# A change to a kernel

A Trainium2 kernel in raw Bass. Each change is traced through the code before it is run; then its result is given, and at the end why.

## The inputs

From the reference program:

~~~python
D_MODEL = 1024
BATCH = 1
SEQ = 1024
DEPTH = 1
GRID_W = 64
CTX_LEN = 256
D_SSD = D_MODEL
SSD_HEADDIM = 64
SSD_HEADS = D_SSD // SSD_HEADDIM
SSD_GROUPS = 4
SSD_HEADS_PER_GROUP = SSD_HEADS // SSD_GROUPS
SSD_STATE = 128
CONV_W = 5
CHUNK = 128
CONV_DIM = D_SSD + 2 * SSD_GROUPS * SSD_STATE
D_FOURIER = D_MODEL // 2
FOURIER_GROUPS = 4
FOURIER_CH = D_FOURIER // FOURIER_GROUPS
D_MIX = D_SSD + D_FOURIER
D_PROJ = D_SSD + CONV_DIM + 2 * SSD_HEADS + D_FOURIER
N_EXPERT_GROUPS = 4
EXPERTS_PER_GROUP = 8
N_EXPERTS = N_EXPERT_GROUPS * EXPERTS_PER_GROUP
TOP_K_INNER = 2
D_EXPERT = D_MODEL // 2
EXPERT_BLOCK = 128
EPS = 1e-6
SSM_WIDTH = D_MODEL // 2
SSM_GROUP_CH = 16
SSM_GROUPS = SSM_WIDTH // SSM_GROUP_CH
SSM_STATE = 64
SGU_WIDTH = D_MODEL // 2
SGU_HEADS = 8
SGU_HEAD_DIM = SGU_WIDTH // SGU_HEADS
SGU_CHUNK = 128
IN_WIDTH = SSM_WIDTH + 2 * SGU_WIDTH
N_GROUPS = 4
N_EXPERTS_2 = N_GROUPS * EXPERTS_PER_GROUP
TOP_K = 2
D_FF_EXPERT = D_MODEL // 2
def setup_inputs(seed=0):
    out = dict(first_inputs(seed))
    for name, value in second_inputs(seed + 1).items():
        if name != "x":
            out[name + "_2"] = value
    return out
def setup_inputs(seed=0):
    import zlib
    import numpy as np
    out = dict(_drawn_inputs(seed))
    spreads = {}
    factors = {}
    for name, (base, spread) in spreads.items():
        noise = np.random.default_rng([zlib.crc32(name.encode()), seed]).standard_normal(out[name].shape)
        drawn = base * np.exp(spread * noise) if base else spread * noise
        out[name] = jnp.asarray(drawn.astype(out[name].dtype))
    for name, factor in factors.items():
        out[name] = (out[name] * factor).astype(out[name].dtype)
    return out
~~~

## The kernel

This version passes the check below. Parts that the changes do not touch are left out, as marked.

~~~python
import math
from contextlib import ExitStack
import concourse.bass as bass
from concourse import mybir
P = 128
D = 1024
SEQ = 1024
T = SEQ // P
J = D // P
N_EXPERTS = 32
# ... lines 11 to 16 stand in the diff
TINY = 1e-37
POOL_DMA_SEMAPHORES = 9
PAD = 4 * SEQ
F32 = mybir.dt.float32
F32R = mybir.dt.float32r
I32 = mybir.dt.int32
U32 = mybir.dt.uint32
ALU = mybir.AluOpType
ACT = mybir.ActivationFunctionType
AX = mybir.AxisListType
def bc(ap, n, axis):
    wide = ap.unsqueeze(axis)
    shape = list(wide.shape)
    shape[axis] = n
    return wide.broadcast_to(shape)
def moe_phase(nc, tag, x_in, mod, norm_w, w_rg, b_rg, w_re, b_re, w_gate, w_up, w_down, yrows, pool_dma, keep):
    xr_dram = nc.dram_tensor(f"{tag}_xr", (SEQ, D), F32, kind="Internal").ap()
    blk_dram = nc.dram_tensor(f"{tag}_blk", (1, 4 * NPAIR), I32, kind="Internal").ap()
    x_t = x_in.rearrange("(t p) d -> t p d", p=P)
    xr_t = xr_dram.rearrange("(t p) d -> t p d", p=P)
    NE, NG = w_gate.shape[0], w_re.shape[0]
    EG = NE // NG
    NF = w_gate.shape[2]
# ... lines 40 to 45 stand in the diff
        def sem(name):
            return ctx.enter_context(nc.semaphore(f"{tag}_{name}"))
        def kept(name, shape, dt=F32):
            return keep.enter_context(nc.sbuf_tensor(f"{tag}_{name}", shape, dt))
        X, ident = kept("X", [P, T, D]), kept("ident", [P, P])
        gate1, gate2, ss, rstd = (kept(n, [P, T]) for n in ("gate1", "gate2", "ss", "rstd"))
        pos1, pos2 = kept("pos1", [P, T], I32), kept("pos2", [P, T], I32)
        NB = NPAIR + 2
        NHI = NB * PAIR // SB
        WF = J // 2 * NF
        idx_a, idx_b = (sb(n, [P, NB], I32) for n in ("idxa", "idxb"))
        idx_w, first = sb("idxw", [P, NB], I32), sb("first", [P, 1], I32)
# ... lines 58 to 62 left out
        wide.append(w_down.rearrange("e (p c) d -> (e p) (c d)", c=JF))
# ... lines 64 to 67 left out
        with ExitStack() as c2:
            def sb2(name, shape, dt=F32):
                return c2.enter_context(nc.sbuf_tensor(f"{tag}_{name}", shape, dt))
# ... lines 71 to 86 left out
            iota_p = sb2("iota_p", [P, 1])
            tokf = sb2("tokf", [P, T])
            iota_s = sb2("iota_s", [P, NHI])
# ... lines 90 to 111 left out
            nbig, nsml = sb2("nbig", [P, NE]), sb2("nsml", [P, NE])
            thr = sb2("thr", [P, NE])
            onese = sb2("onese", [P, NE])
            bend, send = sb2("bend", [P, NE]), sb2("send", [P, NE])
            bst, sst = sb2("bst", [P, NE]), sb2("sst", [P, NE])
            sbase, bbase = sb2("sbase", [P, NE]), sb2("bbase", [P, NE])
            half, npair, over, gain = (sb2(n, [P, 1]) for n in ("half", "npair", "over", "gain"))
            slot = sb2("slot", [P, T, NE])
            place = sb2("place", [P, T, NE])
            pr = sb2("pr", [P, T, NE])
            posf = sb2("posf", [P, T])
            early = sb2("early", [P, NE])
# ... lines 124 to 130 stand in the diff
            ps_l = ps2("ps_l", [P, T, 64])
            ps_q = ps2("ps_q", [P, 2, 512])
            ps_r, ps_c = (ps_q[:, 0, h * T * NE:(h + 1) * T * NE].rearrange("p (t e) -> p t e", e=NE) for h in range(2))
            ps_f = ps_q[:, 1, 0:2 * NB].rearrange("p (c i) -> p c i", c=2)
            ps_e = ps_q[:, 0, 0:NB]
            s_x = [sem(f"x{i}") for i in range(T)]
            s_par = sem("par")
            s_wr, s_br, s_wrc = sem("wr"), sem("br"), sem("wrc")
            s_sh = sem("sh")
            s_const = sem("const")
            s_sq = sem("sq")
            s_var = sem("var")
# ... lines 143 to 159 left out
            with nc.Block() as block:
                @block.sync
                def _(sp):
# ... lines 163 to 168 left out
                            sp.dma_start(shrow[:, :], mod[3 * D:4 * D].partition_broadcast(P)).then_inc(s_sh, 16)
                        if t == 3:
                            sp.dma_start(wrg[:, :, :], w_rg.rearrange("(p j) g -> p j g", j=J)).then_inc(s_wr, 16)
                            sp.dma_start(wre[:, :, :, :], w_re.rearrange("g (p j) e -> p g j e", j=J)).then_inc(s_wr, 16)
                    sp.dma_start(br[:, 0:NG], b_rg.partition_broadcast(P)).then_inc(s_br, 16)
                    sp.dma_start(br[:, NG:NG + NE], b_re.rearrange("g e -> (g e)").partition_broadcast(P)).then_inc(s_br, 16)
                    for t in range(T):
                        sp.wait_ge(s_xs, t + 1)
                        sp.dma_start(xr_t[t], xs[:, t % RXS, :]).then_inc(s_sr[t % RXS], 16)
                    for p in range(6):
                        sp.dma_start(w_b[p][:, :], piece_b(1, p)).then_inc(s_wb[p], 16)
                    for r in range(RXS):
# ... lines 181 to 186 stand in the diff
                                   allow_small_or_imprecise_dtypes=True).then_inc(s_const, 1)
                    nc.gpsimd.iota(tokf[:, :], [[P, T]], base=-PAD, channel_multiplier=1,
                                   allow_small_or_imprecise_dtypes=True).then_inc(s_const, 1)
                    nc.gpsimd.iota(iota_s[:, :], [[1, NHI]], base=0, channel_multiplier=0,
                                   allow_small_or_imprecise_dtypes=True).then_inc(s_const, 1)
                    nc.gpsimd.memset(ones[:, :], 1.0).then_inc(s_const, 1)
                    pool.wait_ge(s_const, 5)
                    nc.gpsimd.affine_select(out=SU[:, :], in_=ones[:, :], compare_op=ALU.is_gt, fill=0.0, base=0,
                                            pattern=[[1, P]], channel_multiplier=-1).then_inc(s_const, 1)
                    nc.gpsimd.affine_select(out=ident[:, :], in_=ones[:, :], compare_op=ALU.is_equal, fill=0.0,
                                            base=0, pattern=[[1, P]], channel_multiplier=-1).then_inc(s_const, 1)
                    pool.wait_ge(s_wr, 32)
# ... lines 199 to 302 left out
                def _(v):
                    n = [0]
                    def link(ins):
                        n[0] += 1
                        ins.then_inc(s_d, 1)
                        v.wait_ge(s_d, n[0])
# ... lines 309 to 364 left out
                    link(nc.vector.tensor_reduce(sg[:, :], eg[:, :, :], AX.X, ALU.add))
# ... lines 366 to 374 left out
                    link(nc.vector.tensor_scalar(nbig[:, :], cnt[:, :], 1.0 / P, (P - 1.0) / P - 0.5 + 0.5 / P, ALU.mult, ALU.add))
                    link(nc.vector.tensor_scalar(nbig[:, :], nbig[:, :], ROUND, None, ALU.add))
                    link(nc.vector.tensor_scalar(nbig[:, :], nbig[:, :], -ROUND, None, ALU.add))
                    link(nc.vector.scalar_tensor_tensor(out=nbig[:, :], in0=cnt[:, :], scalar=SB + 0.5, in1=nbig[:, :],
                                                        op0=ALU.is_gt, op1=ALU.mult))
                    link(nc.vector.tensor_scalar(nbig[:, 0:1], nbig[:, 0:1], 1.0, None, ALU.max))
                    link(nc.vector.tensor_scalar(thr[:, :], nbig[:, :], float(P), None, ALU.mult))
                    link(nc.vector.tensor_tensor(nsml[:, :], cnt[:, :], thr[:, :], ALU.is_gt))
                    link(nc.vector.memset(nsml[:, 1:2], 1.0))
                    for n_, end, st in ((nbig, bend, bst), (nsml, send, sst)):
                        link(nc.vector.tensor_tensor_scan(end[:, :], onese[:, :], n_[:, :], 0.0, ALU.mult, ALU.add))
                        link(nc.vector.tensor_tensor(st[:, :], end[:, :], n_[:, :], ALU.subtract))
                    n_big, n_sml = bend[:, NE - 1:NE], send[:, NE - 1:NE]
                    v.sem_inc(s_step, 1)
                    link(nc.vector.tensor_tensor(half[:, :], n_big, n_sml, ALU.add))
                    link(nc.vector.tensor_scalar(half[:, :], half[:, :], 0.5, 0.25, ALU.mult, ALU.add))
# ... lines 391 to 397 stand in the diff
                    link(nc.vector.tensor_scalar(sbase[:, :], sbase[:, :], gain[:, 0:1], over[:, 0:1], ALU.mult, ALU.add))
                    link(nc.vector.scalar_tensor_tensor(out=sbase[:, :], in0=sst[:, :], scalar=float(PAIR), in1=sbase[:, :],
                                                        op0=ALU.mult, op1=ALU.add))
                    link(nc.vector.tensor_tensor(sbase[:, :], sbase[:, :], thr[:, :], ALU.subtract))
                    link(nc.vector.tensor_scalar(bbase[:, :], bst[:, :], float(PAIR), None, ALU.mult))
                    v.sem_inc(s_step, 1)
                    link(nc.vector.tensor_tensor(slot[:, :, :], ps_r[:, :, :], Tc[:, :, :], ALU.add))
                    link(nc.vector.tensor_scalar(place[:, :, :], slot[:, :, :], 1.0 / P, 0.5 / P - 0.5, ALU.mult, ALU.add))
                    link(nc.vector.tensor_scalar(place[:, :, :], place[:, :, :], ROUND, None, ALU.add))
                    link(nc.vector.tensor_scalar(place[:, :, :], place[:, :, :], -ROUND, None, ALU.add))
                    link(nc.vector.scalar_tensor_tensor(out=place[:, :, :], in0=place[:, :, :], scalar=float(PAIR - P),
                                                        in1=bc(bbase[:, :], T, 1), op0=ALU.mult, op1=ALU.add))
                    link(nc.vector.tensor_tensor(place[:, :, :], place[:, :, :], bc(sbase[:, :], T, 1), ALU.subtract))
                    link(nc.vector.tensor_tensor(pr[:, :, :], slot[:, :, :], bc(thr[:, :], T, 1), ALU.is_lt))
                    link(nc.vector.tensor_tensor(place[:, :, :], place[:, :, :], pr[:, :, :], ALU.mult))
                    link(nc.vector.tensor_tensor(place[:, :, :], place[:, :, :], bc(sbase[:, :], T, 1), ALU.add))
                    link(nc.vector.tensor_tensor(slot[:, :, :], slot[:, :, :], place[:, :, :], ALU.add))
                    for Mk, pos in ((M1, pos1), (M2, pos2)):
                        link(nc.vector.tensor_tensor(pr[:, :, :], Mk[:, :, :], slot[:, :, :], ALU.mult))
                        link(nc.vector.tensor_reduce(posf[:, :], pr[:, :, :], AX.X, ALU.add))
                        k = 0 if pos is pos1 else 1
                        nc.vector.tensor_copy(pos[:, :], posf[:, :])
                        link(nc.vector.tensor_scalar(ph[:, :], posf[:, :], 1.0 / SB, 0.5 / SB - 0.5, ALU.mult, ALU.add))
                        link(nc.vector.tensor_scalar(ph[:, :], ph[:, :], ROUND, None, ALU.add))
                        link(nc.vector.tensor_scalar(ph[:, :], ph[:, :], -ROUND, None, ALU.add))
                        link(nc.vector.scalar_tensor_tensor(out=pl[:, :], in0=ph[:, :], scalar=-float(SB), in1=posf[:, :],
                                                            op0=ALU.mult, op1=ALU.add))
                        link(nc.vector.tensor_tensor(ol[:, k, :, :], bc(iota_s[:, 0:SB], T, 1), bc(pl[:, :], SB, 2), ALU.is_equal))
# ... lines 426 to 432 stand in the diff
                    link(nc.vector.tensor_scalar(upper[:, :], iota_p[:, :], SB - 0.5, 2.0 * PAD, ALU.is_gt, ALU.add))
                    v.wait_ge(s_ft, 1)
# ... lines 435 to 458 stand in the diff
    return X, ident, gate1, gate2, ss, rstd, pos1, pos2, s_ga
def mixed_moe(nc, tag, mix, mod, norm_w, w_rg, b_rg, w_re, b_re, w_gate, w_up, w_down, final_w, x_out, yrows, pool_dma):
    xr_dram = nc.dram_tensor(f"{tag}_xr", (SEQ, D), F32, kind="Internal").ap()
    blk_dram = nc.dram_tensor(f"{tag}_blk", (1, 4 * NPAIR), I32, kind="Internal").ap()
    out_t = x_out.rearrange("(t p) d -> t p d", p=P)
    xr_t = xr_dram.rearrange("(t p) d -> t p d", p=P)
    NE, NG = w_gate.shape[0], w_re.shape[0]
    EG = NE // NG
    NF = w_gate.shape[2]
    JF = NF // P
    s_xb, s_ga, s_wa = pool_dma[0:2], pool_dma[2:6], pool_dma[6:9]
    xr_half = xr_dram.rearrange("s (h d) -> (s h) d", h=2)
    with ExitStack() as ctx:
# ... lines 472 to 475 left out
        X = sb("X", [P, T, D])
        ident = sb("ident", [P, P])
        NB = NPAIR + 2
        NHI = NB * PAIR // SB
        gate1, gate2, ss, rstd = (sb(n, [P, T]) for n in ("gate1", "gate2", "ss", "rstd"))
        pos1, pos2 = sb("pos1", [P, T], I32), sb("pos2", [P, T], I32)
        idx_a, idx_b = (sb(n, [P, NB], I32) for n in ("idxa", "idxb"))
        idx_w, first = sb("idxw", [P, NB], I32), sb("first", [P, 1], I32)
# ... lines 484 to 493 left out
        wide.append(w_down.rearrange("e (p c) d -> (e p) (c d)", c=JF))
# ... lines 495 to 498 left out
        with ExitStack() as c2:
            size = [4 * (D + D // 2 + 12 * WF)]
            def sb2(name, shape, dt=F32):
                size[0] += 4 * math.prod(shape[1:])
                return c2.enter_context(nc.sbuf_tensor(f"{tag}_{name}", shape, dt))
            def ps2(name, shape, dt=F32):
                return c2.enter_context(nc.psum_tensor(f"{tag}_{name}", shape, dt))
            ph, pl = sb2("ph", [P, T]), sb2("pl", [P, T])
            oh, ol = sb2("oh", [P, 2, T, NHI]), sb2("ol", [P, 2, T, SB])
            dg, eg = sb2("dg", [P, T, NG]), sb2("eg", [P, T, NG])
            sg, de, e2, den, posf = (sb2(n, [P, T]) for n in ("sg", "de", "e2", "den", "posf"))
            M2, slot, place, pr = (sb2(n, [P, T, NE]) for n in ("M2", "slot", "place", "pr"))
            nbig, nsml, thr, bend, send, bst, sst, sbase, bbase, early = (
                sb2(n, [P, NE]) for n in ("nbig", "nsml", "thr", "bend", "send", "bst", "sst", "sbase", "bbase", "early"))
# ... lines 513 to 519 stand in the diff
            xs = sb2("xs", [P, RXS, D])
            xT = sb2("xT", [P, J, P])
            srow, shrow = sb2("srow", [P, D]), sb2("shrow", [P, D])
            nrow = X[:, T - 1, :]
            wr = sb2("wr", [P, J, NG + NE])
            wrg, wre = sb2("wrg", [P, J, NG]), sb2("wre", [P, NG, J, EG])
            br = sb2("br", [P, NG + NE])
            SU, ones = sb2("SU", [P, P]), sb2("ones", [P, P])
            iota_e, iota_p = sb2("iota_e", [P, NE]), sb2("iota_p", [P, 1])
            tokf, iota_s = sb2("tokf", [P, T]), sb2("iota_s", [P, NHI])
            nb0, onese = sb2("nb0", [P, NE]), sb2("onese", [P, NE])
            L, LE = sb2("L", [P, T, 8 + NE]), sb2("LE", [P, T, NE])
            mg, igf, me, ief = (sb2(n, [P, T, 8]) for n in ("mg", "igf", "me", "ief"))
# ... lines 533 to 539 left out
            ps_f = acc[:, 1, 0:2 * NB].rearrange("p (c i) -> p c i", c=2)
            ps_e = acc[:, 0, 0:NB]
# ... lines 542 to 551 left out
            with nc.Block() as block:
# ... lines 553 to 579 left out
                def _(pool):
                    nc.gpsimd.iota(iota_e[:, :], [[1, NE]], base=0, channel_multiplier=0,
                                   allow_small_or_imprecise_dtypes=True).then_inc(s_const, 1)
                    nc.gpsimd.iota(iota_p[:, :], [[0, 1]], base=0, channel_multiplier=1,
# ... lines 584 to 586 left out
                    nc.gpsimd.iota(iota_s[:, :], [[1, NHI]], base=0, channel_multiplier=0,
# ... lines 588 to 702 left out
                def _(v):
                    n = [0]
                    def link(ins):
                        n[0] += 1
                        ins.then_inc(s_d, 1)
                        v.wait_ge(s_d, n[0])
# ... lines 709 to 773 left out
                    link(nc.vector.scalar_tensor_tensor(out=nbig[:, :], in0=ps_n, scalar=1.0 / P, in1=nb0[:, :], op0=ALU.mult, op1=ALU.add))
                    link(nc.vector.tensor_scalar(nbig[:, :], nbig[:, :], ROUND, None, ALU.add))
                    link(nc.vector.tensor_scalar(nbig[:, :], nbig[:, :], -ROUND, None, ALU.add))
                    link(nc.vector.scalar_tensor_tensor(out=nbig[:, :], in0=ps_n, scalar=SB + 0.5, in1=nbig[:, :],
                                                        op0=ALU.is_gt, op1=ALU.mult))
                    link(nc.vector.tensor_scalar(nbig[:, 0:1], nbig[:, 0:1], 1.0, None, ALU.max))
                    link(nc.vector.tensor_scalar(thr[:, :], nbig[:, :], float(P), None, ALU.mult))
                    link(nc.vector.tensor_tensor(nsml[:, :], ps_n, thr[:, :], ALU.is_gt))
                    link(nc.vector.memset(nsml[:, 1:2], 1.0))
                    for n_, end, st in ((nbig, bend, bst), (nsml, send, sst)):
                        link(nc.vector.tensor_tensor_scan(end[:, :], onese[:, :], n_[:, :], 0.0, ALU.mult, ALU.add))
                        link(nc.vector.tensor_tensor(st[:, :], end[:, :], n_[:, :], ALU.subtract))
                    n_big, n_sml = bend[:, NE - 1:NE], send[:, NE - 1:NE]
                    v.sem_inc(s_step, 1)
                    link(nc.vector.tensor_tensor(half[:, :], n_big, n_sml, ALU.add))
                    link(nc.vector.tensor_scalar(half[:, :], half[:, :], 0.5, 0.25, ALU.mult, ALU.add))
# ... lines 790 to 796 stand in the diff
                    link(nc.vector.tensor_scalar(sbase[:, :], sbase[:, :], gain[:, 0:1], over[:, 0:1], ALU.mult, ALU.add))
                    link(nc.vector.scalar_tensor_tensor(out=sbase[:, :], in0=sst[:, :], scalar=float(PAIR), in1=sbase[:, :],
                                                        op0=ALU.mult, op1=ALU.add))
                    link(nc.vector.tensor_tensor(sbase[:, :], sbase[:, :], thr[:, :], ALU.subtract))
                    link(nc.vector.tensor_scalar(bbase[:, :], bst[:, :], float(PAIR), None, ALU.mult))
                    v.sem_inc(s_step, 1)
                    v.wait_ge(s_rank, 2)
                    link(nc.vector.tensor_scalar(place[:, :, :], ps_r, 1.0 / P, 0.5 / P - 0.5, ALU.mult, ALU.add))
                    link(nc.vector.tensor_scalar(place[:, :, :], place[:, :, :], ROUND, None, ALU.add))
                    link(nc.vector.tensor_scalar(place[:, :, :], place[:, :, :], -ROUND, None, ALU.add))
                    link(nc.vector.scalar_tensor_tensor(out=place[:, :, :], in0=place[:, :, :], scalar=float(PAIR - P),
                                                        in1=bc(bbase[:, :], T, 1), op0=ALU.mult, op1=ALU.add))
                    link(nc.vector.tensor_tensor(place[:, :, :], place[:, :, :], bc(sbase[:, :], T, 1), ALU.subtract))
                    link(nc.vector.tensor_tensor(pr[:, :, :], ps_r, bc(thr[:, :], T, 1), ALU.is_lt))
# ... lines 811 to 813 left out
                    for Mk, pos in ((M1, pos1), (M2, pos2)):
                        link(nc.vector.tensor_tensor(pr[:, :, :], Mk[:, :, :], slot[:, :, :], ALU.mult))
                        link(nc.vector.tensor_reduce(posf[:, :], pr[:, :, :], AX.X, ALU.add))
                        k = 0 if pos is pos1 else 1
                        nc.vector.tensor_copy(pos[:, :], posf[:, :])
                        link(nc.vector.tensor_scalar(ph[:, :], posf[:, :], 1.0 / SB, 0.5 / SB - 0.5, ALU.mult, ALU.add))
                        link(nc.vector.tensor_scalar(ph[:, :], ph[:, :], ROUND, None, ALU.add))
                        link(nc.vector.tensor_scalar(ph[:, :], ph[:, :], -ROUND, None, ALU.add))
                        link(nc.vector.scalar_tensor_tensor(out=pl[:, :], in0=ph[:, :], scalar=-float(SB), in1=posf[:, :],
                                                            op0=ALU.mult, op1=ALU.add))
                        link(nc.vector.tensor_tensor(ol[:, k, :, :], bc(iota_s[:, 0:SB], T, 1), bc(pl[:, :], SB, 2), ALU.is_equal))
                        nc.vector.tensor_tensor(oh[:, k, :, :], bc(iota_s[:, :], T, 1), bc(ph[:, :], NHI, 2), ALU.is_equal)
                        nc.vector.tensor_tensor(ol[:, k, :, :], ol[:, k, :, :], bc(tokf[:, :], SB, 2), ALU.mult).then_inc(s_pos, 1)
                        v.wait_ge(s_pos, k + 1)
                    v.wait_ge(s_eg, 2)
                    link(nc.vector.tensor_reduce(sg[:, :], eg[:, :, :], AX.X, ALU.add))
                    link(nc.vector.scalar_tensor_tensor(out=den[:, :], in0=e2[:, :], scalar=1.0, in1=sg[:, :],
# ... lines 831 to 837 stand in the diff
                    link(nc.vector.tensor_scalar(upper[:, :], iota_p[:, :], SB - 0.5, 2.0 * PAD, ALU.is_gt, ALU.add))
                    v.wait_ge(s_ft, 1)
# ... lines 840 to 863 stand in the diff
        moe_tail(nc, tag, sem, X, x_a, ident, ss, rstd, gate1, gate2, pos1, pos2, yrows, s_ga, final_w, out_t)
def mixed_output(nc, m_dram, w_v, x_rows, gate):
    K, R = D // P, 4
    def alloc(to, tag):
        wh, wl = (to.enter_context(nc.sbuf_tensor(f"{tag}_{n}", [P, K, D], F32R)) for n in ("wh", "wl"))
        mh, ml = (to.enter_context(nc.sbuf_tensor(f"{tag}_{n}", [P, K, SEQ], F32R)) for n in ("mh", "ml"))
        grow = to.enter_context(nc.sbuf_tensor(f"{tag}_grow", [P, D], F32))
        return (wh, wl, mh, ml, grow), 4 * (2 * K * D + 2 * K * SEQ + D)
    def programs(nc, tag, ctx, sem, mixed, ring, X, acc, s_mm, s_y, s_x):
        wh, wl, mh, ml, grow = mixed
        s_raw = [sem(f"raw{r}") for r in range(R)]
        s_hi, s_lo, s_g, s_t = (sem(k) for k in ("hi", "lo", "sg", "st2"))
# ... lines 876 to 931 left out
        def sb2(name, shape, dt=F32):
            return c2.enter_context(nc.sbuf_tensor(f"{tag}_{name}", shape, dt))
# ... lines 934 to 963 left out
                def link(ins):
                    n[0] += 1
                    ins.then_inc(s_v, 1)
                    v.wait_ge(s_v, n[0])
# ... lines 968 to 1290 left out
        self.engine, self.semaphore, self.n = engine, semaphore, 0
# ... lines 1292 to 1464 left out
H, G, HD, NS, CW = 16, 4, 64, 128, 5
# ... lines 1466 to 1471 left out
def mixer1_in(nc, x_t, c_t, mod, norm1, w_v, conv_w, conv_b, ssd_norm, dt_bias, a_log, ident, masks, cwb, bT, cT,
# ... lines 1473 to 1476 left out
    NCH, RO = F0 + G, 3
# ... lines 1478 to 1494 left out
    with ExitStack() as ctx:
# ... lines 1496 to 1559 left out
        with nc.Block() as block:
            @block.gpsimd
            def _(pool):
# ... lines 1563 to 1565 left out
                for tile, op, sign in ((ident, ALU.is_equal, 1), (LE_, ALU.is_ge, 1), (GT, ALU.is_gt, -1),
                                       (GE, ALU.is_ge, -1), (LT, ALU.is_gt, 1)):
# ... lines 1568 to 1927 left out
def ssd_scan(nc, masks, ident, xs_dram, b_dram, bT, cT, eend, etot, acs, lnd, a_dram, d_skip, z_dram, y_dram, ssq):
    LE_, GT, GE, LT, ONE = masks
    jobs = []
    for a, b in zip(list(range(T, TT)) + list(range(T)), list(reversed(range(T, TT))) + list(reversed(range(T)))):
# ... lines 1932 to 1935 left out
    for k, i in enumerate(lat):
        if jobs[i][1] in seen:
            close.append(k)
# ... lines 1939 to 2193 left out
def fourier(nc, f_dram, fh, fl, w_four, dft, rot, mod_parts):
    C, NB = G * P, 2
    CB = C // NB
    with ExitStack() as ctx:
# ... lines 2198 to 2203 left out
        used = list(nc.released_uncleared_semaphores)
# ... lines 2205 to 2219 left out
        with nc.Block() as block:
            @block.gpsimd
            def _(pool):
                mod_clear(pool)
                pool.sem_clear(range(min(used), max(used) + 1))
# ... lines 2225 to 2234 left out
            def _(pe):
# ... lines 2236 to 2255 left out
                for g in range(G):
                    pe.wait_ge(s_g, g * NB // G + 1)
# ... lines 2258 to 2281 left out
            def _(v):
# ... lines 2283 to 2289 left out
                def butterflies(n):
                    v.wait_ge(s_ev, 4 * G // NB * (n + 1))
# ... lines 2292 to 2347 left out
def mixer1_out(nc, tag, fh, fl, y_dram, ssq, ncol, w_y, w_f, x_rows, gate, out_rows):
    KY, KF, R, TH, RX = J, G, 4, T // 2, 3
    K = KY + KF
    korder = list(range(KY, K)) + list(range(KY))
    with ExitStack() as ctx:
# ... lines 2353 to 2367 left out
        for k in korder:
            units.append(("w", k, 0))
            if k < KY:
                units.append(("y", k, 0))
# ... lines 2372 to 2643 left out
def mixer2_front(nc, h_t, mod, norm1, w_in, w_gate, b_gate, a_re, a_im, b_re, b_im, c_re, c_im, d_skip, log_step,
                 w_glu, b_glu, ln_g, ln_b, sgu_w, sgu_b, combine, yrows, final_w, ya_dram, yb_dram, gates, area, ahead):
    X, ident, gate1, gate2, ss1, rstd1, pos1, pos2, s_ga = combine
# ... lines 2647 to 2649 left out
    NCH, NB = L0 + M2, G0 + 2
# ... lines 2651 to 2669 left out
    with ExitStack() as ctx:
# ... lines 2671 to 2728 left out
        with ExitStack() as st:
# ... lines 2730 to 2779 left out
            with nc.Block() as block:
                @block.gpsimd
                def _(pool):
# ... lines 2783 to 2793 left out
                    nc.gpsimd.affine_select(out=tril[:, :], in_=ones[:, :], compare_op=ALU.is_ge, fill=0.0, base=0,
# ... lines 2795 to 2797 left out
                    for n in range(NB + 2):
                        low(pool, n)
                @block.sync
                def _(sp):
# ... lines 2802 to 2831 left out
                    for n in range(3, NB + 2):
# ... lines 2833 to 2838 left out
                def _(pe):
# ... lines 2840 to 2912 left out
                    for n in range(2, NB):
# ... lines 2914 to 2926 left out
                def _(act):
# ... lines 2928 to 2980 left out
                    for i, (n, g) in enumerate(order[0:done[NB - 1]]):
# ... lines 2982 to 3170 left out
        with ExitStack() as st:
# ... lines 3172 to 3211 left out
            with nc.Block() as block:
                @block.gpsimd
                def _(pool):
                    for n in range(NB + 2, NCH):
                        low(pool, n)
                @block.sync
                def _(sp):
# ... lines 3219 to 3221 left out
                    for n in range(NB + 2, NB + 7):
# ... lines 3223 to 3230 left out
                    for n in range(NB + 7, NCH):
# ... lines 3232 to 3245 left out
                def _(pe):
# ... lines 3247 to 3286 left out
                    for i, (n, g) in enumerate(order[done[NB - 1]:]):
# ... lines 3288 to 3304 left out
                def _(act):
# ... lines 3306 to 3334 left out
                    for i, (n, g) in enumerate(order[done[NB - 1]:]):
# ... lines 3336 to 3464 left out
                            ahead_low(v, (1, 2, 5).index(k))
def mixer2_phase(nc, h_in, mod, norm1, w_in, w_gate, b_gate, a_re, a_im, b_re, b_im, c_re, c_im, d_skip, log_step,
                 w_glu, b_glu, ln_g, ln_b, sgu_w, sgu_b, w_a, w_b, w_out, combine, keep, yrows, final_w):
    h_t = h_in.rearrange("(t p) d -> t p d", p=P)
    yb_dram = nc.dram_tensor("x2_yb", (P, M2, SEQ), F32, kind="Internal").ap()
    ya_dram = nc.dram_tensor("x2_ya", (P, M2, SEQ), F32, kind="Internal").ap()
    m_dram = nc.dram_tensor("x2_m", (P, D // P, SEQ), F32, kind="Internal").ap()
    gates = nc.dram_tensor("x2_gates", (2, D // P, P, SEQ), F32, kind="Internal").ap()
    with keep, ExitStack() as both:
        area = both.enter_context(nc.sbuf_tensor("x2_area", [P, 2, J, SEQ], F32R))
        ahead = branch_ahead(nc, both, area, combine[0], yb_dram, w_b)
        mixer2_front(nc, h_t, mod, norm1, w_in, w_gate, b_gate, a_re, a_im, b_re, b_im, c_re, c_im, d_skip, log_step,
# ... lines 3477 to 3482 stand in the diff
        @block.gpsimd
        def _(pool):
            pool.sem_clear(range(min(used), max(used) + 1))
def two_blocks(nc, i, out):
    with ExitStack() as ctx:
        pool_dma = [ctx.enter_context(nc.semaphore(f"pool_dma{k}")) for k in range(2 * POOL_DMA_SEMAPHORES)]
        run_blocks(nc, i, out, pool_dma)
def run_blocks(nc, i, out, pool_dma):
    mod1 = nc.dram_tensor("mod1", (2, 6 * D), F32, kind="Internal").ap()
    yrows = nc.dram_tensor("yrows", (NPAIR * PAIR, D), F32, kind="Internal").ap()
    mod2 = nc.dram_tensor("mod2", (1, 6 * D), F32, kind="Internal").ap()
    stage = [nc.dram_tensor(f"stage{k}", (SEQ, D), F32, kind="Internal").ap() for k in range(2)]
    mod_phase(nc, [i["c"][0], i["c_ctx"]], i["w_mod"][0][:, 0:2 * D], i["b_mod"][0][0:2 * D], mod1[:, 0:2 * D])
    mixer1_phase(nc, i["x"][0], i["ctx"][0], mod1, *(i[n][0] for n in (
        "norm1", "w_in", "conv_w", "conv_b", "dt_bias", "a_log", "d_skip", "ssd_norm", "w_four", "w_out")),
# ... lines 3498 to 3504 stand in the diff
    free_semaphores(nc)
    mix = mixer2_phase(nc, stage[1], mod2[0], *(i[n + "_2"][0] for n in (
        "norm1_g", "w_in", "w_gate", "b_gate", "ssm_a_re", "ssm_a_im", "ssm_b_re", "ssm_b_im", "ssm_c_re", "ssm_c_im",
        "ssm_d", "ssm_log_step", "w_glu", "b_glu", "sgu_ln_g", "sgu_ln_b", "sgu_w", "sgu_b", "w_branch_a", "w_branch_b",
        "w_out")), combine, keep, yrows, i["final_norm"])
    free_semaphores(nc)
    mixed_moe(nc, "m2", mix, mod2[0], *(i[n + "_2"][0] for n in (
        "norm2_g", "w_router_group", "b_router_group", "w_router_expert", "b_router_expert", "w1", "w3", "w2")),
        i["norm_f_g_2"], out[0], yrows, pool_dma[POOL_DMA_SEMAPHORES:])
def kernel(**inputs):
    import numpy as _np
    import concourse.bacc as _bacc
# ... lines 3517 to 3521 left out
    for name, a in list(inputs.items()) + [("dft", dft), ("rot", rot)]:
# ... lines 3523 to 3529 left out
~~~

## The check

Each version is built for the chip and then run in the instruction-level simulator with its race detector on. The run must end, and the outputs must be finite and agree with the reference within bounds. A version can fail by a data race, a semaphore race, a deadlock, NaN or inf, wrong values, a read of memory that it has not written, or a refusal by the build. The simulator fills memory that was never written with NaN and refuses most reads of bytes that still belong to an earlier tile. The race detector takes semaphore waits and drains, with what follows from them, as order. Queue order serves between TensorE's matmuls and transposes, except in the row-tile case below; on another engine it does not order a compute instruction's write after an earlier compute instruction's read, whatever the distance. It also counts as data races, when nothing orders them, two engines on one PSUM bank and 32-partition quadrant, reads included; two matmuls from different row tiles of one tiling mode into one bank and quadrant; and two Pool instructions in which different Q7 cores both read or both write the same 16 partitions, the cores being counted from each operand's start partition. A wait on an engine's compute instruction covers its earlier compute instructions. Most reads of SBUF or PSUM bytes last written under another tensor's name are refused, padding included.

## Change 1, to the kernel above

~~~diff
--- before.py
+++ after.py
@@ -11,6 +11,7 @@
 SB = 64
 PAIR = P + SB
 NPAIR = 32
+MID = 10
 EPS = 1e-6
 NEG = -1e30
 ROUND = 1.5 * 2.0 ** 23
@@ -40,6 +41,7 @@
     JF = NF // P
     s_xb, s_ga, s_wa = pool_dma[0:2], pool_dma[2:6], pool_dma[6:9]
     xr_half = xr_dram.rearrange("s (h d) -> (s h) d", h=2)
+    stale = stale_semaphores(nc)
     with ExitStack() as ctx:
         def sb(name, shape, dt=F32):
             return ctx.enter_context(nc.sbuf_tensor(f"{tag}_{name}", shape, dt))
@@ -124,7 +126,8 @@
             later = sb2("later", [P, 1])
             isbig, upper = sb2("isbig", [P, 1]), sb2("upper", [P, 1])
             spread, weight, again = (sb2(n, [P, NB]) for n in ("spread", "weight", "again"))
-            filled = sb2("filled", [P, 1])
+            filled, room, hole, closed, past = (sb2(n, [P, 1]) for n in ("filled", "room", "hole", "closed", "past"))
+            behind, empty = sb2("behind", [P, NE]), sb2("empty", [P, NB])
             idf = sb2("idf", [P, 4])
             ids = sb2("ids", [P, 4], I32)
             ps_t = ps2("ps_t", [P, 2, J, P])
@@ -181,6 +184,7 @@
                         sp.wait_ge(s_sr[r], 16 * (T // RXS))
                 @block.gpsimd
                 def _(pool):
+                    clear_semaphores(pool, stale)
                     nc.gpsimd.iota(iota_e[:, :], [[1, NE]], base=0, channel_multiplier=0,
                                    allow_small_or_imprecise_dtypes=True).then_inc(s_const, 1)
                     nc.gpsimd.iota(iota_p[:, :], [[0, 1]], base=0, channel_multiplier=1,
@@ -391,7 +395,15 @@
                     link(nc.vector.tensor_scalar(half[:, :], half[:, :], ROUND, None, ALU.add))
                     link(nc.vector.tensor_scalar(half[:, :], half[:, :], -ROUND, None, ALU.add))
                     link(nc.vector.tensor_tensor(npair[:, :], half[:, :], n_big, ALU.max))
-                    link(nc.vector.tensor_tensor(over[:, :], n_big, npair[:, :], ALU.subtract))
+                    link(nc.vector.tensor_tensor(room[:, :], npair[:, :], n_big, ALU.subtract))
+                    link(nc.vector.tensor_scalar(behind[:, :], bst[:, :], float(MID), None, ALU.is_ge))
+                    link(nc.vector.scalar_tensor_tensor(out=bst[:, :], in0=behind[:, :], scalar=room[:, 0:1], in1=bst[:, :],
+                                                        op0=ALU.mult, op1=ALU.add))
+                    link(nc.vector.tensor_tensor(behind[:, :], behind[:, :], nbig[:, :], ALU.mult))
+                    link(nc.vector.tensor_reduce(hole[:, :], behind[:, :], AX.X, ALU.add))
+                    link(nc.vector.tensor_tensor(hole[:, :], n_big, hole[:, :], ALU.subtract))
+                    link(nc.vector.tensor_tensor(closed[:, :], hole[:, :], room[:, :], ALU.add))
+                    link(nc.vector.tensor_tensor(over[:, :], hole[:, :], npair[:, :], ALU.subtract))
                     link(nc.vector.tensor_scalar(over[:, :], over[:, :], float(PAIR), None, ALU.mult))
                     link(nc.vector.tensor_scalar(gain[:, :], over[:, :], -1.0, float(P), ALU.mult, ALU.add))
                     link(nc.vector.tensor_scalar(sbase[:, :], sst[:, :], npair[:, 0:1], None, ALU.is_lt))
@@ -426,7 +438,12 @@
                         nc.vector.tensor_tensor(oh[:, k, :, :], bc(iota_s[:, :], T, 1), bc(ph[:, :], NHI, 2), ALU.is_equal)
                         nc.vector.tensor_tensor(ol[:, k, :, :], ol[:, k, :, :], bc(tokf[:, :], SB, 2), ALU.mult).then_inc(s_pos, 1)
                         v.wait_ge(s_pos, k + 1)
-                    link(nc.vector.tensor_scalar(early[:, :], bend[:, :], iota_p[:, 0:1], None, ALU.is_le))
+                    link(nc.vector.tensor_scalar(past[:, :], iota_p[:, :], closed[:, 0:1], -1.0, ALU.is_ge, ALU.mult))
+                    link(nc.vector.scalar_tensor_tensor(out=isbig[:, :], in0=iota_p[:, :], scalar=hole[:, 0:1], in1=past[:, :],
+                                                        op0=ALU.is_lt, op1=ALU.subtract))
+                    link(nc.vector.scalar_tensor_tensor(out=past[:, :], in0=past[:, :], scalar=room[:, 0:1], in1=iota_p[:, :],
+                                                        op0=ALU.mult, op1=ALU.add))
+                    link(nc.vector.tensor_scalar(early[:, :], bend[:, :], past[:, 0:1], None, ALU.is_le))
                     link(nc.vector.tensor_reduce(idf[:, 0:1], early[:, :], AX.X, ALU.add))
                     link(nc.vector.tensor_scalar(early[:, :], send[:, :], iota_p[:, 0:1], None, ALU.is_le))
                     link(nc.vector.tensor_reduce(idf[:, 1:2], early[:, :], AX.X, ALU.add))
@@ -435,24 +452,27 @@
                     nc.vector.tensor_scalar(idx_a[:, :], ps_f[:, 0, :], float(PAD), None, ALU.add).then_inc(s_fi, 1)
                     nc.vector.tensor_scalar(idx_b[:, :], ps_f[:, 1, :], 2.0, upper[:, 0:1], ALU.mult, ALU.add).then_inc(s_fi, 1)
                     link(nc.vector.tensor_scalar(later[:, :], iota_p[:, :], npair[:, 0:1], None, ALU.add))
-                    link(nc.vector.tensor_tensor(later[:, :], later[:, :], n_big, ALU.subtract))
+                    link(nc.vector.tensor_tensor(later[:, :], later[:, :], hole[:, :], ALU.subtract))
                     link(nc.vector.tensor_scalar(early[:, :], send[:, :], later[:, 0:1], None, ALU.is_le))
                     link(nc.vector.tensor_reduce(idf[:, 3:4], early[:, :], AX.X, ALU.add))
-                    link(nc.vector.tensor_tensor(isbig[:, :], iota_p[:, :], n_big, ALU.is_lt))
                     link(nc.vector.tensor_tensor(idf[:, 0:1], idf[:, 0:1], idf[:, 3:4], ALU.subtract))
                     link(nc.vector.scalar_tensor_tensor(out=idf[:, 0:1], in0=idf[:, 0:1], scalar=isbig[:, 0:1], in1=idf[:, 3:4],
                                                         op0=ALU.mult, op1=ALU.add))
-                    link(nc.vector.tensor_scalar(idf[:, 0:2], idf[:, 0:2], float(NE - 1), None, ALU.min))
+                    link(nc.vector.tensor_scalar(idf[:, 1:2], idf[:, 1:2], float(NE - 1), None, ALU.min))
                     link(nc.vector.tensor_copy(idf[:, 2:3], npair[:, :]))
                     nc.vector.tensor_copy(ids[:, :], idf[:, :]).then_inc(s_blk, 1)
                     nc.vector.tensor_scalar(spread[:, :], ident[:, 0:NB], idf[:, 0:1], None, ALU.mult).then_inc(s_spread, 1)
                     v.wait_ge(s_we, 1)
                     link(nc.vector.tensor_scalar(weight[:, :], ps_e, float(P), iota_p[:, 0:1], ALU.mult, ALU.add))
                     link(nc.vector.tensor_tensor(again[:, 1:NB], weight[:, 1:NB], weight[:, 0:NB - 1], ALU.is_equal))
-                    link(nc.vector.tensor_scalar(filled[:, :], n_sml, n_big, npair[:, 0:1], ALU.add, ALU.subtract))
-                    link(nc.vector.tensor_tensor(filled[:, :], filled[:, :], n_big, ALU.max))
+                    link(nc.vector.tensor_scalar(filled[:, :], n_sml, npair[:, 0:1], 0.0, ALU.subtract, ALU.max))
+                    link(nc.vector.tensor_tensor(filled[:, :], filled[:, :], hole[:, :], ALU.add))
                     link(nc.vector.scalar_tensor_tensor(out=again[:, 1:NB], in0=iota_s[:, 1:NB], scalar=filled[:, 0:1],
                                                         in1=again[:, 1:NB], op0=ALU.is_ge, op1=ALU.add))
+                    link(nc.vector.scalar_tensor_tensor(out=again[:, 1:NB], in0=iota_s[:, 1:NB], scalar=npair[:, 0:1],
+                                                        in1=again[:, 1:NB], op0=ALU.is_ge, op1=ALU.add))
+                    link(nc.vector.tensor_scalar(empty[:, :], iota_s[:, 0:NB], closed[:, 0:1], None, ALU.is_ge))
+                    link(nc.vector.tensor_tensor(again[:, 1:NB], again[:, 1:NB], empty[:, 1:NB], ALU.subtract))
                     link(nc.vector.scalar_tensor_tensor(out=idx_w[:, 1:NB], in0=again[:, 1:NB], scalar=8.0 * NE * P,
                                                         in1=weight[:, 1:NB], op0=ALU.mult, op1=ALU.add))
         expert_pairs(nc, tag, w_a, w_b, s_wa, s_wb, wide, idx_w, piece_b, NE, NF, xr_dram, xr_half, blk_dram, yrows, ident, s_xb, sem, idx_a, idx_b, x_a, x_b, mod[5 * D:6 * D])
@@ -513,7 +533,8 @@
             half, npair, over, gain, later, isbig, upper = (
                 sb2(n, [P, 1]) for n in ("half", "npair", "over", "gain", "later", "isbig", "upper"))
             spread, weight, again = (sb2(n, [P, NB]) for n in ("spread", "weight", "again"))
-            filled = sb2("filled", [P, 1])
+            filled, room, hole, closed, past = (sb2(n, [P, 1]) for n in ("filled", "room", "hole", "closed", "past"))
+            behind, empty = sb2("behind", [P, NE]), sb2("empty", [P, NB])
             idf, ids = sb2("idf", [P, 4]), sb2("ids", [P, 4], I32)
             if mixed_bytes > size[0]:
                 sb2("pad", [P, (mixed_bytes - size[0]) // 4])
@@ -790,7 +811,15 @@
                     link(nc.vector.tensor_scalar(half[:, :], half[:, :], ROUND, None, ALU.add))
                     link(nc.vector.tensor_scalar(half[:, :], half[:, :], -ROUND, None, ALU.add))
                     link(nc.vector.tensor_tensor(npair[:, :], half[:, :], n_big, ALU.max))
-                    link(nc.vector.tensor_tensor(over[:, :], n_big, npair[:, :], ALU.subtract))
+                    link(nc.vector.tensor_tensor(room[:, :], npair[:, :], n_big, ALU.subtract))
+                    link(nc.vector.tensor_scalar(behind[:, :], bst[:, :], float(MID), None, ALU.is_ge))
+                    link(nc.vector.scalar_tensor_tensor(out=bst[:, :], in0=behind[:, :], scalar=room[:, 0:1], in1=bst[:, :],
+                                                        op0=ALU.mult, op1=ALU.add))
+                    link(nc.vector.tensor_tensor(behind[:, :], behind[:, :], nbig[:, :], ALU.mult))
+                    link(nc.vector.tensor_reduce(hole[:, :], behind[:, :], AX.X, ALU.add))
+                    link(nc.vector.tensor_tensor(hole[:, :], n_big, hole[:, :], ALU.subtract))
+                    link(nc.vector.tensor_tensor(closed[:, :], hole[:, :], room[:, :], ALU.add))
+                    link(nc.vector.tensor_tensor(over[:, :], hole[:, :], npair[:, :], ALU.subtract))
                     link(nc.vector.tensor_scalar(over[:, :], over[:, :], float(PAIR), None, ALU.mult))
                     link(nc.vector.tensor_scalar(gain[:, :], over[:, :], -1.0, float(P), ALU.mult, ALU.add))
                     link(nc.vector.tensor_scalar(sbase[:, :], sst[:, :], npair[:, 0:1], None, ALU.is_lt))
@@ -831,7 +860,12 @@
                                                         op0=ALU.add, op1=ALU.mult))
                     link(nc.vector.reciprocal(gate1[:, :], den[:, :]))
                     link(nc.vector.tensor_tensor(gate2[:, :], gate1[:, :], e2[:, :], ALU.mult))
-                    link(nc.vector.tensor_scalar(early[:, :], bend[:, :], iota_p[:, 0:1], None, ALU.is_le))
+                    link(nc.vector.tensor_scalar(past[:, :], iota_p[:, :], closed[:, 0:1], -1.0, ALU.is_ge, ALU.mult))
+                    link(nc.vector.scalar_tensor_tensor(out=isbig[:, :], in0=iota_p[:, :], scalar=hole[:, 0:1], in1=past[:, :],
+                                                        op0=ALU.is_lt, op1=ALU.subtract))
+                    link(nc.vector.scalar_tensor_tensor(out=past[:, :], in0=past[:, :], scalar=room[:, 0:1], in1=iota_p[:, :],
+                                                        op0=ALU.mult, op1=ALU.add))
+                    link(nc.vector.tensor_scalar(early[:, :], bend[:, :], past[:, 0:1], None, ALU.is_le))
                     link(nc.vector.tensor_reduce(idf[:, 0:1], early[:, :], AX.X, ALU.add))
                     link(nc.vector.tensor_scalar(early[:, :], send[:, :], iota_p[:, 0:1], None, ALU.is_le))
                     link(nc.vector.tensor_reduce(idf[:, 1:2], early[:, :], AX.X, ALU.add))
@@ -840,24 +874,27 @@
                     nc.vector.tensor_scalar(idx_a[:, :], ps_f[:, 0, :], float(PAD), None, ALU.add).then_inc(s_fi, 1)
                     nc.vector.tensor_scalar(idx_b[:, :], ps_f[:, 1, :], 2.0, upper[:, 0:1], ALU.mult, ALU.add).then_inc(s_fi, 1)
                     link(nc.vector.tensor_scalar(later[:, :], iota_p[:, :], npair[:, 0:1], None, ALU.add))
-                    link(nc.vector.tensor_tensor(later[:, :], later[:, :], n_big, ALU.subtract))
+                    link(nc.vector.tensor_tensor(later[:, :], later[:, :], hole[:, :], ALU.subtract))
                     link(nc.vector.tensor_scalar(early[:, :], send[:, :], later[:, 0:1], None, ALU.is_le))
                     link(nc.vector.tensor_reduce(idf[:, 3:4], early[:, :], AX.X, ALU.add))
-                    link(nc.vector.tensor_tensor(isbig[:, :], iota_p[:, :], n_big, ALU.is_lt))
                     link(nc.vector.tensor_tensor(idf[:, 0:1], idf[:, 0:1], idf[:, 3:4], ALU.subtract))
                     link(nc.vector.scalar_tensor_tensor(out=idf[:, 0:1], in0=idf[:, 0:1], scalar=isbig[:, 0:1], in1=idf[:, 3:4],
                                                         op0=ALU.mult, op1=ALU.add))
-                    link(nc.vector.tensor_scalar(idf[:, 0:2], idf[:, 0:2], float(NE - 1), None, ALU.min))
+                    link(nc.vector.tensor_scalar(idf[:, 1:2], idf[:, 1:2], float(NE - 1), None, ALU.min))
                     link(nc.vector.tensor_copy(idf[:, 2:3], npair[:, :]))
                     nc.vector.tensor_copy(ids[:, :], idf[:, :]).then_inc(s_blk, 1)
                     nc.vector.tensor_scalar(spread[:, :], ident[:, 0:NB], idf[:, 0:1], None, ALU.mult).then_inc(s_spread, 1)
                     v.wait_ge(s_we, 1)
                     link(nc.vector.tensor_scalar(weight[:, :], ps_e, float(P), iota_p[:, 0:1], ALU.mult, ALU.add))
                     link(nc.vector.tensor_tensor(again[:, 1:NB], weight[:, 1:NB], weight[:, 0:NB - 1], ALU.is_equal))
-                    link(nc.vector.tensor_scalar(filled[:, :], n_sml, n_big, npair[:, 0:1], ALU.add, ALU.subtract))
-                    link(nc.vector.tensor_tensor(filled[:, :], filled[:, :], n_big, ALU.max))
+                    link(nc.vector.tensor_scalar(filled[:, :], n_sml, npair[:, 0:1], 0.0, ALU.subtract, ALU.max))
+                    link(nc.vector.tensor_tensor(filled[:, :], filled[:, :], hole[:, :], ALU.add))
                     link(nc.vector.scalar_tensor_tensor(out=again[:, 1:NB], in0=iota_s[:, 1:NB], scalar=filled[:, 0:1],
                                                         in1=again[:, 1:NB], op0=ALU.is_ge, op1=ALU.add))
+                    link(nc.vector.scalar_tensor_tensor(out=again[:, 1:NB], in0=iota_s[:, 1:NB], scalar=npair[:, 0:1],
+                                                        in1=again[:, 1:NB], op0=ALU.is_ge, op1=ALU.add))
+                    link(nc.vector.tensor_scalar(empty[:, :], iota_s[:, 0:NB], closed[:, 0:1], None, ALU.is_ge))
+                    link(nc.vector.tensor_tensor(again[:, 1:NB], again[:, 1:NB], empty[:, 1:NB], ALU.subtract))
                     link(nc.vector.scalar_tensor_tensor(out=idx_w[:, 1:NB], in0=again[:, 1:NB], scalar=8.0 * NE * P,
                                                         in1=weight[:, 1:NB], op0=ALU.mult, op1=ALU.add))
         expert_pairs(nc, tag, w_a, w_b, s_wa, s_wb, wide, idx_w, piece_b, NE, NF, xr_dram, xr_half, blk_dram, yrows, ident, s_xb, sem, idx_a, idx_b, x_a, x_b, mod[5 * D:6 * D])
@@ -3477,6 +3514,17 @@
                      w_glu, b_glu, ln_g, ln_b, sgu_w, sgu_b, combine, yrows, final_w, ya_dram, yb_dram, gates, area, ahead)
         merge(nc, ya_dram, gates, w_a, w_b, m_dram, ahead, combine[0])
     return mixed_output(nc, m_dram, w_out.rearrange("(m p) n -> p m n", p=P), lambda t: h_t[t], mod[2 * D:3 * D])
+def stale_semaphores(nc):
+    return list(nc.released_uncleared_semaphores)
+def clear_semaphores(pool, numbers):
+    runs = []
+    for n in sorted(numbers):
+        if runs and n == runs[-1][1] + 1:
+            runs[-1][1] = n
+        else:
+            runs.append([n, n])
+    for a, b in runs:
+        pool.sem_clear(range(a, b + 1))
 def free_semaphores(nc):
     used = list(nc.released_uncleared_semaphores)
     with nc.Block() as block:
@@ -3498,7 +3546,6 @@
         i["dft"], i["rot"], yrows, stage[0],
         (i["c"][0], i["w_mod"][0][:, 2 * D:], i["b_mod"][0][2 * D:], mod1[0:1, 2 * D:]),
         [(i["c_2"][0], i["w_ada_2"][0], i["b_ada_2"][0], mod2)])
-    free_semaphores(nc)
     keep = ExitStack()
     combine = moe_phase(nc, "m1", stage[0], mod1[0], *(i[n][0] for n in (
         "norm2", "w_rg", "b_rg", "w_re", "b_re", "w_eg", "w_eu", "w_ed")), yrows, pool_dma[:POOL_DMA_SEMAPHORES], keep)
~~~

### Trace

1. The diff, in order.
 - `MID = 10`: a new constant.
 - `moe_phase` start: `stale = stale_semaphores(nc)`, taken before any `sem(...)` of this phase.
 - Buffers: `room, hole, closed, past` [P,1], `behind` [P,NE], `empty` [P,NB], beside `filled`.
 - Pool program: `clear_semaphores(pool, stale)` comes first.
 - Vector, placement: `room`, shifted `bst`, `behind`, `hole`, `closed`, and a new `over`.
 - Vector, expert of each pair: `past`, `isbig`, and `early` against `past`.
 - Vector, late part: `later` uses `hole`. The clamp covers only `idf[:, 1:2]`. `filled`, `again` and `empty` are rewritten.
 - `mixed_moe`: the same, without the semaphore part.
 - Two helpers are added, and one `free_semaphores(nc)` before `moe_phase` is removed.

2. Counts that feed the placement. `nbig` is ceil(cnt/128) where cnt > 64.5, else 0; expert 0 gets at least 1. `nsml` is 1 where cnt > thr, so only for small non-empty experts, and expert 1 is forced to 1. `half` rounds (n_big+n_sml)/2+0.25, which is the ceiling of the half. `npair = max(half, n_big)`, unchanged. `room = npair - n_big`, at least 0.

3. Placement of big blocks. Take n_big = 14 and n_sml = 21, an odd total. Then half = round(17.75) = 18, npair = 18 and room = 4. Suppose starts run 0..13 with one block each. `behind` is 1 for `bst` at least 10. Those starts become 14..17. `behind*nbig` sums to 4, so `hole` = 14-4 = 10 and `closed` = 14. Big pairs are 0..9 and 14..17; 10..13 are free for overflow. An expert whose blocks straddle index 10 starts below it and stays whole, and `hole` is then 11 or more, since the sum is by start. Experts with nbig 0 add nothing. `bbase` is formed from `bst` after the shift, so it follows.

4. Does `hole` reach 0? Expert 0 has start 0 and nbig at least 1, so `hole` is at least 1. Pair 0 remains expert 0. With n_big below 10, no big expert is behind, `hole` = n_big and `closed` = npair, which is the old layout.

5. Placement of small blocks. `over` = (10-18)*192 = -1536, and `gain` = 128+1536. For sst < 18, `sbase` = 1664-1536 = 128, then + sst*192: the small part of pair sst. For sst = 18, `sbase` = -1536+3456 = 1920 = 10*192, the big part of pair 10; sst = 20 gives pair 12. Pair 13 stays unfilled. The general bound is n_sml-npair at most room, since npair is at least half. No overlap with the shifted blocks, and the largest position is below npair*192, as before.

6. Expert id per pair. For p = 5: `past` = 0, `isbig` = 1-0 = 1, `past` becomes 5, and the count of `bend` at most 5 is the old rule. For p = 11: the first `past` is 0, `isbig` = 0. For p = 14: `past` = -1, `isbig` = 0+1 = 1, `past` = -4+14 = 10, so the eleventh big block is found with the unshifted `bend`. For p = 17 it is 13. With room 0, hole = closed and every p is big. The `early` on `send` still uses `iota_p`. `later` = p+18-10: p = 10 gives 18, which matches sst = 18 in step 5.

7. The lost clamp. For p at or above npair, `past` is at least n_big, so column 0 is 32. For the unfilled pair 13, `later` = 21 = n_sml and column 0 is also 32. Does that index reach memory beyond 32*128 rows? `weight` = 4096+p there. `again`, per column:
 - i < `filled` = max(3,0)+10 = 13: only the equality.
 - i = 13: equality+1.
 - i = 14..17: equality+1-1 = equality.
 - i at or above 18: equality+1+1-1, at least 1.
 So every 32 gets `8.0*NE*P` added and sits far past the table, as skipped loads already do. The largest, 2*32768+4223, is exact in fp32.

8. Would a clamp have been needed for the equality? At i = 14 the comparison is with pair 13's value. With 32 there, no real expert is equal, so the weights load. With 31 it could have been skipped wrongly; dropping the clamp on column 0 is consistent. In the filled hole, pair 10 differs from pair 9's expert: one is small-only and the other big-only. The big part of pair 13 loads nothing while its predecessor's weights remain, which are finite; it has no tokens.

9. Does `ids` column 0 = 32 hurt a reader? It goes to `blk_dram` through `s_blk`. The consumer is in `expert_pairs`, whose lines are left out. Column 1, the expert of the small part, is still clamped. Column 2 is npair. Whether column 0 is used as a checked register cannot be settled from the printed lines.

10. n_sml < npair, e.g. n_big 12 and n_sml 3: npair 12, room 0, `filled` = hole. If hole = closed = 10, then i = 10, 11: equality+1+0-1, loaded as needed. Good. With n_big 3 and n_sml 4: npair 4, room 1, filled 3, closed 4; column 3 is skipped and empty. Good.

11. Order on VectorE. The Trainium skill says the drain does not make a same-engine read-after-write safe. Each new instruction is in `link`, which increments `s_d` and waits. `ids` and `spread` read `idf`, with no later write. `behind` is rewritten and re-read under links. `empty` is written over 0:NB before `empty[:, 1:NB]` is read. `isbig` is now written before `s_ft` and read later. `iota_s` has 34*192/64 = 102 columns, at least NB = 34.

12. Operand legality. New [P,1] scalars are fp32 in SBUF, all starting on partition 0, so the two-quadrant hazard is absent. `n_sml` and `n_big` are [P,1] slices of same-type tensors. Immediate and pointer scalars are mixed as in the earlier `idx_b` and `weight` lines. Growth is some 5+32+34 words a partition, a few hundred bytes; the total cannot be formed. In `mixed_moe` the pad shrinks by the amount that `size[0]` grows.

13. Semaphores. `stale` is read before this phase's semaphores exist, so the clear cannot hit `s_const`, `s_x` or others, provided that released numbers are not handed out before a clear; the name `released_uncleared_semaphores` and `fourier`, which clears inside its working block, point that way. `clear_semaphores` makes exact runs, e.g. [30,31,35] gives range(30,32) and range(35,36), so live numbers in gaps, `pool_dma` among them, are untouched. The old users lie in an earlier `nc.Block`, whose end separates them, the same separation that the removed block relied on to clear. An empty `stale` list just yields no run.

14. Can the numbers run out? This phase now draws its first semaphores while the earlier set is uncleared. The core has 256, of which some are reserved; the sums for `mixer1_out` and `moe_phase` are left out. `expert_pairs` allocates after the block with the clear, so its share is relieved. The later `free_semaphores` clears min..max between phases, when only `pool_dma`, allocated earliest, is live.

15. Weighing. No fault follows from the printed lines. Open risks are the semaphore count and a reader of `ids` column 0. The riskiest new access is the `idx_w` load index at the hole, closed by the `again` sum in step 7. The forecast is a pass.

Verdict before the run: it passes the check (chance of passing: 82 in 100).

### Result

The version failed with a semaphore race.

~~~text
SemaphoreRace: SP (I-7011) increments semaphore 187:m1_x0 from 0 to 16 but is not ordered after Pool (I-7054), which cleared it: on hardware the increment may land before that and be discarded.
~~~

## Trying a fix

The message says that SP's I-7011 raises semaphore 187, `m1_x0`, from 0 to 16 with no order after Pool's I-7054, which cleared it. `clear_semaphores` clears exactly the numbers in `stale`, so 187 was in that list and was then handed out again to `sem("x0")`: step 13's proviso does not hold. The clear opens the Pool program of the same `nc.Block()` in which SP starts the `x` loads, and no wait stands between them. Removing `free_semaphores(nc)` before `moe_phase` set this off. A repair must end the clear before any engine enters the phase. Reading `stale` after the allocations would leave reused numbers uncleared, and a wait would itself need a clean semaphore. The separate block supplies the order for every semaphore; the in-phase clear then goes. `mixed_moe` has no such clear.

~~~diff
--- before.py
+++ after.py
@@ -42,5 +42,4 @@
     s_xb, s_ga, s_wa = pool_dma[0:2], pool_dma[2:6], pool_dma[6:9]
     xr_half = xr_dram.rearrange("s (h d) -> (s h) d", h=2)
-    stale = stale_semaphores(nc)
     with ExitStack() as ctx:
         def sb(name, shape, dt=F32):
@@ -185,5 +184,4 @@
                 @block.gpsimd
                 def _(pool):
-                    clear_semaphores(pool, stale)
                     nc.gpsimd.iota(iota_e[:, :], [[1, NE]], base=0, channel_multiplier=0,
                                    allow_small_or_imprecise_dtypes=True).then_inc(s_const, 1)
@@ -3515,15 +3513,4 @@
         merge(nc, ya_dram, gates, w_a, w_b, m_dram, ahead, combine[0])
     return mixed_output(nc, m_dram, w_out.rearrange("(m p) n -> p m n", p=P), lambda t: h_t[t], mod[2 * D:3 * D])
-def stale_semaphores(nc):
-    return list(nc.released_uncleared_semaphores)
-def clear_semaphores(pool, numbers):
-    runs = []
-    for n in sorted(numbers):
-        if runs and n == runs[-1][1] + 1:
-            runs[-1][1] = n
-        else:
-            runs.append([n, n])
-    for a, b in runs:
-        pool.sem_clear(range(a, b + 1))
 def free_semaphores(nc):
     used = list(nc.released_uncleared_semaphores)
@@ -3547,4 +3534,5 @@
         (i["c"][0], i["w_mod"][0][:, 2 * D:], i["b_mod"][0][2 * D:], mod1[0:1, 2 * D:]),
         [(i["c_2"][0], i["w_ada_2"][0], i["b_ada_2"][0], mod2)])
+    free_semaphores(nc)
     keep = ExitStack()
     combine = moe_phase(nc, "m1", stage[0], mod1[0], *(i[n][0] for n in (
~~~

The clear again stands in a block that ends before `moe_phase` begins, as in the version that passed, so semaphore 187 and the other reused numbers are clean before SP raises them. The patch adds no buffer and no semaphore. The remaining risk lies in the placement half of the change, which the race may have hidden: the unclamped 32 in `ids` column 0 and its likely reader in `expert_pairs`, or wrong pair contents. The traced arithmetic of the placement holds. Chance of passing: 85 in 100.

The patched version passed the check.

The run confirms that the race is gone and that the placement half passes the check; the patched version was not run on a chip. The patch cures the fault and gives up the clear inside the phase's own block, with its exact runs. "no wait stands between them" rests partly on left-out lines of SP's program; the message bears it out. The try's "must end the clear before any engine enters the phase" is too strong: it is enough that the increments of the reused numbers, and the waits on them, are ordered after the clear. A block of its own around `clear_semaphores`, at the start of `moe_phase`, would be another place (not run).

## Why change 1 failed

The rule comes from the message: an increment not ordered after a clear may be discarded. Before the change, the clear ended with its own block before any engine entered `moe_phase`, whichever numbers the phase then drew.

A chip would be at risk too. If the increment lands before the clear, it is lost. The Trainium skill says that only the full 16 means a DMA's data landed, so a waiter on that count would likely hang (not run). A leftover value in an uncleared number could also let a wait pass early (not run).

The trace in hindsight. Step 13 took the name `released_uncleared_semaphores` as support for its proviso. The name only says that the numbers are released and uncleared. The snapshot precedes every `sem(...)` of the phase, so any number in it that the block's own semaphores reuse is cleared inside that block, where other engines may already be using it.

Step 13 also leaned on the earlier `nc.Block` having ended. That separates the clear from the old users, not from the new ones. It should have asked which wait puts SP's first increments after Pool's clear. `sp.dma_start(br[:, 0:NG], ...).then_inc(s_br, 16)` shows no wait on Pool before it in the printed part. `fourier` was no proof, since its `used` is read inside its `ExitStack` and the lines before and after it are left out.

Step 14 rests on the same assumption: it fears for the count because the earlier set is uncleared, yet such a number was handed out again before its clear. Step 15 then left this order out of its open risks and forecast a pass. Step 12 counts five new one-word buffers, but `filled` already existed, so four are new; nothing turns on it.

Step 3's example is impossible: 14 big experts with one block each and 21 small ones exceed 32 experts, even with expert 1 forced to be small. Several blocks per expert would be needed. The pair arithmetic itself holds, and the patched version keeps it.

To carry over. When a semaphore clear moves from its own block into the block of the next phase, check whether the list was taken before that phase's semaphores were allocated. For each number that may be reused, find the wait or the block end that orders every other engine's first increment, and any wait on it, after the clear.
